# A change to a kernel

A Trainium2 kernel in raw Bass. Each change is traced through the code before it is run; then its result is given, and at the end why.

## The inputs

From the reference program:

~~~python
D_MODEL = 1024
BATCH = 1
SEQ = 512
DEPTH = 2
DEC_BATCH = 8
DEC_SEQ = 8
PAST_LEN = 256
PAGE_SIZE = 128
POOL_WIDTH = D_MODEL // 4
POOL_WINDOWS = (2, 4, 8, 16)
POOL_GROUP_W = POOL_WIDTH // len(POOL_WINDOWS)
POOL_KEEP = max(POOL_WINDOWS) - 1
GMLP_WIDTH = D_MODEL // 4
GMLP_GROUPS = 4
GMLP_GROUP_W = GMLP_WIDTH // GMLP_GROUPS
CHUNK = 128
N_HEADS = 8
HEAD_DIM = 64
N_KV_HEADS = 2
GQA = N_HEADS // N_KV_HEADS
NSA_WIDTH = N_HEADS * HEAD_DIM
ROT_DIM = HEAD_DIM // 4
ROPE_THETA = 500000.0
CMP_LEN = 32
CMP_STRIDE = 16
CMP_HIDDEN = 2 * HEAD_DIM
SEL_LEN = 64
SEL_TOPN = 16
WINDOW = 512
Q_BLOCK = 128
N_EXPERTS = 16
N_EXPERT_GROUPS = 4
EXPERTS_PER_GROUP = N_EXPERTS // N_EXPERT_GROUPS
TOP_K = 2
D_EXPERT = D_MODEL // 4
DN_ALPHA = (2 * DEPTH) ** 0.25
DN_BETA = (8 * DEPTH) ** -0.25
LN_EPS = 1e-5
NEG_INF = -1e30
FORCE = 1e9
IN_SPLITS = (POOL_WIDTH, GMLP_WIDTH, GMLP_WIDTH, NSA_WIDTH, 6 * N_KV_HEADS * HEAD_DIM, 3 * N_HEADS, 3 * D_MODEL)
~~~

The reference program's inputs, by name, type and shape:

~~~text
x_prompt: float32 [1, 512, 1024]
x_sample: float32 [8, 8, 1024]
cache_cmp_kv: float32 [2, 20, 128, 2, 2, 64]
cache_sel_kv: float32 [2, 20, 128, 2, 2, 64]
state_win_kv: float32 [2, 8, 256, 2, 2, 64]
state_pool: float32 [2, 8, 15, 256]
page_table: int32 [8, 2]
w_in: float32 [2, 1024, 5144]
pool_w: float32 [2, 4, 64, 64]
pool_scale: float32 [2, 256]
gmlp_ln_g: float32 [2, 256]
gmlp_ln_b: float32 [2, 256]
gmlp_ws: float32 [2, 4, 128, 128]
gmlp_bs: float32 [2, 4, 128]
cmp_pe: float32 [2, 2, 32, 64]
cmp_w1: float32 [2, 2, 2048, 128]
cmp_b1: float32 [2, 2, 128]
cmp_w2: float32 [2, 2, 128, 64]
w_branch_pool: float32 [2, 256, 1024]
w_branch_gmlp: float32 [2, 256, 1024]
w_branch_nsa: float32 [2, 512, 1024]
w_out: float32 [2, 1024, 1024]
ln1_g: float32 [2, 1024]
ln1_b: float32 [2, 1024]
ln2_g: float32 [2, 1024]
ln2_b: float32 [2, 1024]
w_router: float32 [1024, 16]
b_router: float32 [16]
w_gate: float32 [2, 16, 1024, 256]
w_up: float32 [2, 16, 1024, 256]
w_down: float32 [2, 16, 256, 1024]
~~~

## The kernel

This version passes the check below. Parts that the changes do not touch are left out, as marked.

~~~python
from contextlib import ExitStack
import numpy as np
import concourse.bass as bass
from concourse import mybir
F32 = mybir.dt.float32
F32R = mybir.dt.float32r
I32 = mybir.dt.int32
BF16 = mybir.dt.bfloat16
ALU = mybir.AluOpType
ACT = mybir.ActivationFunctionType
AX = mybir.AxisListType
D, SEQ, L = 1024, 512, 2
B, TS, PAST, PAGE = 8, 8, 256, 128
NS = B * TS
TOK = SEQ + NS
KT_D = D // 128
NT = SEQ // 128
TILES = [128] * NT + [NS]
NTT = len(TILES)
WIN = (2, 4, 8, 16)
KEEP = 15
# ... lines 22 to 32 left out
XC = SEQ + B * PAST + CL
HC = XC // 2
NG = XC // CS
NB = NG - 2
UW = NG
# ... lines 38 to 50 stand in the diff
_S = {}
_at = 0
for _n, _w in [("w2", 128), ("poolw", 256), ("wsT", 512), ("bsT", 256), ("pscale", 2), ("b1", 2), ("wss", 32),
# ... lines 54 to 57 left out
def constants():
    c = np.zeros((128, NCONST), np.float32)
    def put(name, a):
        lo, hi = _C[name]
        a = np.asarray(a, np.float32)
        c[:a.shape[0], lo:hi] = a.reshape(a.shape[0], hi - lo)
    r = np.arange(128)
    put("ident", np.eye(128))
    put("diag", np.where(r[None, :] <= r[:, None], 0.0, NEG))
    pos = np.zeros((NTT, 128), np.float32)
    for i in range(NT):
        pos[i] = i * 128 + r
    pos[NT, :NS] = PAST + r[:NS] % TS
    inv = (1.0 / (np.float32(500000.0) ** (np.arange(8, dtype=np.float32) / np.float32(8)))).astype(np.float32)
# ... lines 72 to 74 left out
    c32 = np.arange(32)
    ok = (c32[None, None] < 31) & (c32[None, None] * CS + CL - 1 <= (np.arange(NT)[None, :, None] * 128 + r[:, None, None]))
# ... lines 77 to 87 left out
    for w in WIN:
        inside = (s <= t) & (s > t - w)
        b0.append(inside / np.minimum(w, t + 1.0) - (s == t))
        bc.append(inside / float(w) - (s == t))
        bp.append((s - 128 > t - w) / float(w))
        sb, sr = np.arange(B * KEEP) // KEEP, np.arange(B * KEEP) % KEEP - KEEP
        bst.append((sb[:, None] == kb[None]) & (sr[:, None] > kt[None] - w))
        bst[-1] = bst[-1] / float(w)
        same = kb[:, None] == kb[None]
        bnew.append((same & (kt[:, None] <= kt[None]) & (kt[:, None] > kt[None] - w)) / float(w) - np.eye(64))
# ... lines 98 to 104 left out
    m, j = np.arange(4)[:, None], np.arange(4)[None]
    put("pairm", np.tile(np.concatenate([j < m, j > m], 1).reshape(-1), (128, 1)))
    put("th", np.tile(128 * np.arange(5), (128, 1)))
    put("chunk", np.tile(np.arange(32), (128, 1)))
    put("gm", s <= t)
    put("gms", (kb[:, None] == kb[None]) & (kt[:, None] <= kt[None]))
    put("blk", (r // 32)[:, None] == np.arange(4)[None])
    put("rowhead", (r % 32 // 8)[:, None] == np.arange(4)[None])
    put("mhalf", np.full((128, NTT), -0.5))
# ... lines 114 to 119 stand in the diff
    put("pad", np.where(r[:, None] < 127, 8192, spare[None]) + 1)
    put("fix", np.tile(np.where(np.arange(32) < 16, np.arange(32), 0), (128, 1)))
    put("e128", np.tile(128 * np.arange(16), (128, 1)))
    gs = np.zeros((64, 2, 128))
# ... lines 124 to 130 left out
class Steps:
    def __init__(self, eng, sem):
        self.eng, self.sem, self.n = eng, sem, 0
    def after(self, ins):
        self.n += 1
        ins.then_inc(self.sem, 1)
        self.eng.wait_ge(self.sem, self.n)
LAYER_NAME = [""]
def sbuf(nc, name, shape, dt):
    return nc.sbuf_tensor(name + LAYER_NAME[0], shape, dt)
def two_types(nc, ctx, name, shape):
    with sbuf(nc, name + "_low", shape, F32R) as low:
        pass
    return ctx.enter_context(sbuf(nc, name, shape, F32)), low
class Ctx:
    pass
def build(nc, io):
    with ExitStack() as ctx:
        k = Ctx()
        k.nc, k.io = nc, io
        LAYER_NAME[0] = ""
        def sb(name, shape, dt=F32):
            return ctx.enter_context(sbuf(nc, name, shape, dt))
        k.sems = []
        k.by_name = {}
        def sem(name):
            if name not in k.by_name:
                k.by_name[name] = ctx.enter_context(nc.semaphore(name))
                k.sems.append(k.by_name[name])
            return k.by_name[name]
        k.sem = sem
        k.const = sb("const", [128, NCONST])
        k.c = {n: k.const[:, lo:hi] for n, (lo, hi) in _C.items()}
        k.x = sb("x", [128, NTT, D])
        k.xT, k.xT_low = two_types(nc, ctx, "xT", [128, KT_D, TOK])
        k.oT, k.oT_low = two_types(nc, ctx, "oT", [128, KT_D, TOK])
        k.pt = sb("page_ids", [1, B * PAST // PAGE], I32)
        k.mk = sb("mask16", [128, 6 * 128], BF16)
        k.rk = sb("count16", [128, 2, 128], BF16)
        k.wr = sb("w_router", [128, KT_D, E])
        k.br = sb("b_router", [128, E])
        k.ps = ctx.enter_context(nc.psum_tensor("ps", [128, 8, 512], F32))
        k.ident = k.c["ident"]
        k.pt_in, k.router_in, k.x_in = sem("page_ids_in"), sem("router_in"), sem("x_in")
        k.x0_in = [sem(f"x0T_in{q}") for q in range(4)]
        k.first_w = [sem(f"z_first_w_in{u}") for u in range(RING_Z)]
        k.sems.clear()
# ... lines 178 to 183 stand in the diff
            k.next_w, k.next_low = two_types(nc, gap, "next_w", [128, AHEAD, 2 * CW])
            k.next_high = gap.enter_context(sbuf(nc, "next_w_high", [128, AHEAD, 2 * CW], F32R))
        dve_s, act_s, pool_s = sem("dve_step"), sem("act_step"), sem("pool_step")
        for l in range(L):
# ... lines 188 to 191 left out
            with ExitStack() as phase:
                def sp(name, shape, dt=F32):
                    return phase.enter_context(sbuf(nc, name, shape, dt))
                k.z = sp("z", [128, NTT, TM])
                k.qT = sp("qT", [128, GQA, SEQ])
                k.qsT = sp("qsT", [128, B, GQA, TS])
                k.KT = sp("KT", [128, 2, SEQ])
                k.KTs = sp("KT_sample", [128, 2, NS])
# ... lines 200 to 214 left out
            k.w_hi, k.w_lo = sem("gate_up_high"), sem("gate_up_low")
# ... lines 216 to 224 left out
class MergeBuffers:
    def __init__(self, k):
        nc, sem = k.nc, k.sem
        with ExitStack() as ctx:
            def sb(name, shape, dt=F32):
                return ctx.enter_context(sbuf(nc, name, shape, dt))
            self.ring, self.ring_low = two_types(nc, ctx, "w_ring", [128, RING_M, 1536])
            self.ring_high = sb("w_high", [128, HRING_M, 1536], F32R)
            self.tanh_gate, self.part = sb("tanh_gate", [128, 2, TOK]), sb("branch_part", [128, TOK])
            assert RING_M * 1536 + HRING_M * 1536 + 3 * TOK >= RING_E * 4096
            self.oT_high = sb("oT_high", [128, KT_D, TOK], F32R)
            self.mT, self.mT_low = two_types(nc, ctx, "mergedT", [128, KT_D, TOK])
            self.mT_high = sb("mergedT_high", [128, KT_D, TOK], F32R)
            self.xT_high = sb("xT_high", [128, KT_D, TOK], F32R)
# ... lines 239 to 244 stand in the diff
        self.x_hi, self.x_lo = sem("x_high_ready"), sem("x_low_ready")
        self.w_hi, self.w_lo = sem("w_high_ready"), sem("w_low_ready")
def front(k):
    nc, io, l, ps, c = k.nc, k.io, k.layer, k.ps, k.c
    sem = k.sem
# ... lines 250 to 254 left out
    x_hi, x_lo, w_hi, w_lo = sem("z_x_high"), sem("z_x_low"), sem("z_w_high"), sem("z_w_low")
    pages_in, const_in, pages_sorted = sem("cmp_pages_in"), sem("constants_in"), sem("cmp_pages_sorted")
    pe_in = sem("cmp_pe_in")
    unit_done, z_done, z_out = sem("z_unit_done"), sem("z_done"), sem("z_out")
# ... lines 259 to 277 left out
    with ExitStack() as ctx:
        st = ctx.enter_context(sbuf(nc, "v_stats", [128, NTT, 6], F32))
        mv = ctx.enter_context(sbuf(nc, "v_mv", [128, NTT, 2], F32))
        rs = ctx.enter_context(sbuf(nc, "v_rstd", [128, NTT], F32))
        bias = ctx.enter_context(sbuf(nc, "cmp_bias", [128, 4], F32))
        gt = ctx.enter_context(sbuf(nc, "gate_tmp", [128, 2, NKV, 3, 4], F32))
        mx = ctx.enter_context(sbuf(nc, "row_max", [128, 3, NKV], F32))
        den = ctx.enter_context(sbuf(nc, "den", [128, 3, NKV], F32))
        rden = ctx.enter_context(sbuf(nc, "den_inverse", [128, 3, NKV], F32))
        mxc = ctx.enter_context(sbuf(nc, "cmp_max", [128, NT, NH], F32))
        wc = ctx.enter_context(sbuf(nc, "cmp_weight", [128, NT, NH], F32))
        xh = k.oT_low
        with ExitStack() as early:
            def se(name, shape, dt=F32):
                return early.enter_context(sbuf(nc, name, shape, dt))
            XT = se("XT", [128, 2, CS // 2, NKV, UW])
            uT = se("uT", [128, 2, TOK])
# ... lines 295 to 297 left out
            pages = [k.qT[:, :, :].rearrange("p i s -> p (i s)").rearrange("p (h v t) -> p h v t", h=NKV, v=2),
                     se("cmp_pages_b", [128, NKV, 2, 512])[:, :, :, :]]
# ... lines 300 to 306 stand in the diff
            k.z_w_in, k.z_split, k.z_done, k.z_units, k.z_results = w_in, (w_hi, w_lo, x_hi, x_lo), z_done, 20, 24
            w1 = se("w1", [128, 2, CS, HID])
            wmT = se("wmT", [128, 4, 128])
            wmsT = se("wmsT", [128, 4, NS])
# ... lines 311 to 315 left out
        with ExitStack() as late:
            def sl(name, shape, dt=F32):
                return late.enter_context(sbuf(nc, name, shape, dt))
# ... lines 319 to 321 left out
            cp = sl("cmp_probs", [128, NT, NH, 32])
# ... lines 323 to 325 left out
        block = ctx.enter_context(nc.Block())
# ... lines 327 to 331 left out
        TH = TOK // 2
# ... lines 333 to 360 left out
        def unit_ended(eng, u):
# ... lines 362 to 365 left out
            else:
                eng.wait_ge(unit_done, (u - DONE) // 4 * 3 + u % 4 + 1)
# ... lines 368 to 372 left out
        def _(sp):
# ... lines 374 to 397 left out
            if l == 0:
                sp.dma_start(k.x[:, 0:NT, :], io["xp"].rearrange("(i p) d -> p i d", p=128)).then_inc(k.x_in, 16)
                sp.dma_start(k.x[0:NS, NT, :], io["xs"]).then_inc(k.x_in, 16)
# ... lines 401 to 405 left out
            for n, (op, os) in enumerate([("o_cmp_p", "o_cmp_s"), ("o_sel_p", "o_sel_s"), ("o_win_p", None)]):
                cols = slice(KV0 + 256 * n, KV0 + 256 * (n + 1))
                sp.dma_start(io[op][l].rearrange("(i p) c -> p i c", p=128), k.z[:, 0:NT, cols]).then_inc(k.stored, 16)
                if os:
                    sp.dma_start(io[os][l], k.z[0:NS, NT, cols]).then_inc(k.stored, 16)
                else:
                    for b in range(B):
                        sp.dma_start(io["o_win_s"][l, b, PAST - TS:PAST, :],
                                       k.z[b * TS:(b + 1) * TS, NT, cols]).then_inc(k.stored, 16)
            sp.wait_ge(z_out, NRES)
            sp.dma_start(io["o_pool_p"][l], k.z[128 - KEEP:128, NT - 1, A0:A0 + 256]).then_inc(k.stored, 16)
            for b in range(B):
                sp.dma_start(io["o_pool_s"][l, b, KEEP - TS:KEEP, :],
                               k.z[b * TS:(b + 1) * TS, NT, A0:A0 + 256]).then_inc(k.stored, 16)
            sp.wait_ge(vn_ready, 1)
            sp.dma_start(io["o_gmlp_s"][l], vn[0:NS, NT, :]).then_inc(vn_stored, 16)
# ... lines 422 to 434 left out
        def _(pool):
            pool.memset(k.z[64:128, NT, :], 0.0).then_inc(z_cleared, 1)
# ... lines 437 to 454 left out
        def project_tensor(pe):
# ... lines 456 to 459 left out
            for u in range(DONE, NU):
                chunk, q = u // 4, u % 4
                if u >= SPLIT:
                    pe.wait_ge(w_lo, u + 1 - SPLIT)
# ... lines 464 to 488 left out
                if q < 3:
                    last.then_inc(unit_done, 1)
# ... lines 491 to 781 left out
        def mix_scalar(act):
# ... lines 783 to 799 left out
            act.copy(k.KTs[:, :, :], ps[:, 1, 0:2 * NS].rearrange("p (u t) -> p u t", u=2)).then_inc(t_out, 1)
# ... lines 801 to 812 left out
        def attend_scalar(act):
# ... lines 814 to 844 left out
            def output(gr):
# ... lines 846 to 854 left out
                act.copy(k.oT[:, 4 + i, 0:SEQ], ps[:, 6 + gr % 2, :]).then_inc(o_out, 1)
# ... lines 856 to 879 left out
        def project_vector(dve):
# ... lines 881 to 900 left out
            def w_low(u):
# ... lines 902 to 904 left out
                rest(wl[:, u % RING, 0:width[u]], w32[:, u % RING, 0:width[u]],
                     wh[:, u % HRING, 0:width[u]]).then_inc(w_lo, 1)
# ... lines 907 to 926 left out
        def mix_vector(dve):
# ... lines 928 to 957 left out
            dve.tensor_tensor(vn[:, :, :], vn[:, :, :],
                              s["vb"].unsqueeze(1).broadcast_to([128, NTT, 256]), ALU.add).then_inc(vn_ready, 1)
# ... lines 960 to 962 left out
            dve.tensor_copy(dT[:, :, SEQ:TOK], ps[:, 4, 0:128].rearrange("p (a t) -> p a t", a=2)).then_inc(d_out, 1)
# ... lines 964 to 1008 left out
            dve.tensor_copy(hrep[:, :, :, :], hid[:, 2:4, 0:32].unsqueeze(2).broadcast_to([128, NKV, 4, 32])).then_inc(hid_ready, 1)
        def attend_vector(dve):
# ... lines 1011 to 1074 left out
            def merge_low(piece):
                m = k.merge
                if piece < FIRST_M:
                    dve.wait_ge(m.w_hi, piece + 1)
                    dve.tensor_tensor(m.first_low[:, piece, :], m.first[:, piece, :], m.first_high[:, piece, :].bitcast(F32),
                                      ALU.subtract).then_inc(m.w_lo, 1)
                    return
                ks = slice(2 * (piece - FIRST_M), 2 * (piece - FIRST_M) + 2)
                dve.wait_ge(m.x_hi, piece - FIRST_M + 1)
# ... lines 1084 to 1107 left out
STATIC = 14
RING_E = 3
PIECES = 4
PW = 4096 // PIECES
EARLY = 3
class Norm:
    def __init__(self, k, name, row, eps, ctx):
        self.k, self.eps = k, eps
        sem = k.sem
# ... lines 1117 to 1129 left out
        k, rows = self.k, TILES[i]
        return dve.bn_stats(self.st[0:rows, i, h, :], k.x[0:rows, i, h * 512:(h + 1) * 512] if src is None else src[h])
    def spread(self, dve, i):
        k, rows = self.k, TILES[i]
# ... lines 1134 to 1137 left out
        rows = TILES[i]
# ... lines 1139 to 1142 left out
        k, rows = self.k, TILES[i]
# ... lines 1144 to 1146 left out
        for h, cols in enumerate(halves):
# ... lines 1148 to 1151 left out
        for h, cols in enumerate(halves):
# ... lines 1153 to 1156 left out
    def transposes(self, pe, i):
        k, rows = self.k, TILES[i]
        if i:
            pe.wait_ge(self.t_out, i)
        for kk in range(KT_D):
            if kk % 4 == 0:
                pe.wait_ge(self.ready, 2 * i + kk // 4 + 1)
            last = pe.transpose(k.ps[:, 6 + kk // 4, kk % 4 * 128:kk % 4 * 128 + rows],
                                k.x[0:rows, i, kk * 128:(kk + 1) * 128], k.ident[0:rows, 0:rows])
        last.then_inc(self.t_done, 1)
    def copies(self, act, i):
        k, rows = self.k, TILES[i]
# ... lines 1169 to 1173 left out
def merge(k):
    nc, io, l, ps = k.nc, k.io, k.layer, k.ps
    sem = k.sem
    RING, HRING = RING_M, HRING_M
    HALF = D // 2
    w_in, wo_in = k.merge.w_in, [sem(f"late_in{n}") for n in range(4)]
    x_hi, x_lo, w_hi, w_lo = k.merge.x_hi, k.merge.x_lo, k.merge.w_hi, k.merge.w_lo
    m_hi, m_lo, wo_hi, wo_lo = sem("merged_high"), sem("merged_low"), sem("late_high_ready"), sem("late_low_ready")
# ... lines 1182 to 1188 stand in the diff
        tg, part, mT, ml, mh = m.tanh_gate, m.part, m.mT, m.mT_low, m.mT_high
        wo32 = k.oT[:, :, 0:HALF]
# ... lines 1191 to 1193 left out
        block = ctx.enter_context(nc.Block())
        TILE_OF = ((0, 1), (2, 3), (4, 5, 6, 7))
        TH = TOK // 2
        HALVES = (slice(0, TH), slice(TH, TOK))
# ... lines 1198 to 1203 left out
        def _(sp):
            for u in range(FIRST_M, NU):
                if u >= RING + FIRST_M:
                    sp.wait_ge(unit_done, u - RING + 1)
# ... lines 1208 to 1210 left out
                else:
                    kk = 2 * (u - NG_)
# ... lines 1213 to 1218 stand in the diff
            sp.wait_ge(unit_done, NU)
            for n in range(RING_E):
                sp.dma_start(k.gu[:, n, :], io["we"][l, n, :, 0:4096]).then_inc(k.gu_in[n], 16)
            for i, rows in enumerate(TILES):
                sp.wait_ge(norm.ready, 2 * i + 2)
                sp.dma_start(io["x1"][i * 128:i * 128 + rows, :], k.x[0:rows, i, :]).then_inc(x1_stored, 16)
                sp.dma_start(io["ys"][i * 128:i * 128 + rows, :], k.x[0:rows, i, :]).then_inc(k.sum_started, 16)
        @block.tensor
        def _(pe):
# ... lines 1228 to 1233 left out
            for u in range(NG_):
                b, base = u % 3, 4 * (u % 2)
                pe.wait_ge(w_lo, u + 1)
                if u >= 2:
                    pe.wait_ge(b_out, u - 1)
                def w(kk):
                    if u < FIRST_M:
# ... lines 1241 to 1253 left out
                last.then_inc(unit_done, 1)
            pe.wait_ge(b_out, NG_)
            for q in range(4):
                u = NG_ + q
                pe.wait_ge(w_lo, u + 1)
# ... lines 1259 to 1265 left out
                last.then_inc(unit_done, 1)
# ... lines 1267 to 1292 left out
        def _(act):
# ... lines 1294 to 1296 left out
            def w_high(u):
                act.wait_ge(w_in[u % RING], 16 * (u // RING + 1))
                if u >= HRING:
                    act.wait_ge(unit_done, u - HRING + 1)
# ... lines 1301 to 1308 left out
            for u in range(NG_):
# ... lines 1310 to 1312 left out
                act.wait_ge(unit_done, u + 1)
# ... lines 1314 to 1337 left out
        def _(dve):
# ... lines 1339 to 1344 left out
            def w_low(u):
                dve.wait_ge(w_hi, u + 1)
                rest(wl[:, u % RING, 0:width[u]], w32[:, u % RING, 0:width[u]], wh[:, u % HRING, 0:width[u]]).then_inc(w_lo, 1)
# ... lines 1348 to 1379 left out
            dve.wait_ge(unit_done, NU)
# ... lines 1381 to 1386 left out
            for i, rows in enumerate(TILES):
                dve.wait_ge(m_done, i + 1)
                xs = k.x[0:rows, i, HALF:D]
                dve.scalar_tensor_tensor(xs, xs, 2 * ALPHA, ps[0:rows, (i + 5) % 6, :], ALU.mult, ALU.add).then_inc(m_out, 1)
                dve.wait_ge(m_out, NTT + i + 1)
                k.dve.after(norm.half_stats(dve, i, 1))
                norm.spread(dve, i)
                norm.normalise(dve, i)
            for q in range(EARLY):
                cols = slice(q * PW, (q + 1) * PW)
                dve.wait_ge(k.w_hi, q + 1)
                dve.tensor_tensor(k.guL[:, 0, cols], k.gu[:, 0, cols], k.guH[0][:, cols].bitcast(F32), ALU.subtract
# ... lines 1399 to 1404 stand in the diff
class Chunk:
    def __init__(self, n, side, half, raw, raw_nth, slot, dslot, d_nth):
        self.n, self.side, self.half = n, side, half
# ... lines 1408 to 1411 left out
def looped_chunk(p, a):
    n, half = p * 2 + (STATIC + a), p + (STATIC + a) // 2
# ... lines 1414 to 1416 left out
def experts(k):
    nc, io, l, ps, c = k.nc, k.io, k.layer, k.ps, k.c
    sem = k.sem
# ... lines 1420 to 1422 left out
    gu_in, dw_in, w_hi, w_lo = k.gu_in, k.dw_in, k.w_hi, k.w_lo
# ... lines 1424 to 1428 left out
    y_stored = [sem("y_stored_a"), sem("y_stored_b")]
    rows_cleared = sem("rows_cleared")
    x_stored = sem("layer_output_stored")
    placed_ready, y_hi, y_lo = sem("placed_ready"), sem("late_high_ready"), sem("late_low_ready")
    sum_done, added = sem("expert_sum_done"), sem("expert_sum_added")
# ... lines 1434 to 1440 stand in the diff
        def so(name, shape, dt=F32):
            return outer.enter_context(sbuf(nc, name, shape, dt))
# ... lines 1443 to 1445 left out
        with ExitStack() as ctx:
            def sb(name, shape, dt=F32):
                return ctx.enter_context(sbuf(nc, name, shape, dt))
            S3 = [128, NTT, E]
            NTAB = MAXCH + 2
            table = sb("slot_table", [128, 2, NTAB + 1], I32)
            idx = [sb("row_idx_a", [128, 1], I32), sb("row_idx_b", [128, 1], I32)]
            odx = [sb("out_idx_a", [128, 1], I32), sb("out_idx_b", [128, 1], I32)]
            xg = [sb("rows_a", [128, D]), sb("rows_b", [128, D])]
            tgt = [sb("gtanh_a", [128, FE]), sb("gtanh_b", [128, FE])]
            h1 = [sb("hid_a", [128, FE]), sb("hid_b", [128, FE])]
            hT = sb("hidT", [128, 2, 128])
            wslot, wcol = sb("slot_weight", [128, NTAB]), sb("chunk_weight", [128, 2])
            cum, cumx = sb("cum", [1, 1]), sb("cum_before", [128, E + 1])
            big, pf = sb("cmpbuf", [1, 32, E]), sb("plan_f", [1, 40])
            with ExitStack() as routing:
                def sr(name, shape, dt=F32):
                    return routing.enter_context(sbuf(nc, name, shape, dt))
# ... lines 1464 to 1474 left out
                sloti, lane, chunkno = (sr(n, [128, 2 * NTT], I32) for n in ("slot_i", "slot_lane_i", "slot_chunk_i"))
# ... lines 1476 to 1480 left out
                unused = sr("slot_unused", [128, 2, NTAB])
# ... lines 1482 to 1489 left out
            def _(sp):
# ... lines 1491 to 1497 left out
                for n in range(RING_E, STATIC + 1):
# ... lines 1499 to 1503 left out
                with sp.Fori(0, pairs(sp)) as p:
                    even, odd, after = looped_chunk(p, 0), looped_chunk(p, 1), looped_chunk(p, 2)
                    e = [sp.value_load(plan[0:1, bass.ds(ch.n, 1)], min_val=0, max_val=E - 1) for ch in (even, odd, after)]
                    gate = sp.value_load(plan[0:1, bass.ds(p + 34, 1)], min_val=STATIC - 1, max_val=STATIC + 10)
# ... lines 1508 to 1512 left out
                    load_gu(after, e[2])
                    sp.wait_ge(dn_done, odd.n - 1)
                    load_dw(odd, e[1])
                n = sp.value_load(plan[0:1, 32:33], min_val=1, max_val=(MAXCH - STATIC) // 2)
                if l < L - 1:
                    sp.wait_ge(gu_done, n * 2 + STATIC)
                    sp.wait_ge(xt_lo, n * 4 + 2 * (STATIC + 1))
                    for u in range(RING_Z):
# ... lines 1521 to 1528 stand in the diff
                        sp.dma_start(k.next_w[:, u, :].rearrange("p (k n) -> p k n", k=2),
                                     io["wtm"][l + 1, 1, :, 2 * u:2 * u + 2, :]).then_inc(k.z_w_in[u], 16)
            @block.tensor
            def _(pe):
# ... lines 1533 to 1535 left out
                for j, rows in enumerate(TILES):
                    out = ps[:, 1, (j + 1) * E:(NTT + 1) * E].rearrange("p (i e) -> p i e", e=E)
                    last = pe.matmul(out, k.rk[0:rows, 1, :], both[0:rows, j, :].unsqueeze(1).broadcast_to([rows, NTT - j, E]),
                                     start=False, stop=(j == NTT - 1), skip_group_check=True)
                last.then_inc(rank_done, 1)
                for a in (1, 0):
                    pe.wait_ge(lanes_ready, 2 - a)
                    for i, rows in enumerate(TILES):
                        n = a * NTT + i
                        for w in range(2):
                            last = pe.matmul(ps[:, 6, 0:NTAB], R[0:rows, n, :], C3[0:rows, n, w, :],
# ... lines 1547 to 1550 left out
                for n in range(2 * NTT):
                    rows = TILES[n % NTT]
                    for w in range(3):
                        last = pe.matmul(ps[:, 7, 0:NTAB], R[0:rows, n, :], CW3[0:rows, n, w, :], start=(n == 0 and w == 0),
# ... lines 1555 to 1561 left out
                def next_rows_t(ch):
                    pe.wait_ge(x_in[1 - ch.side], (ch.half + ch.side + 1) * 16)
                    rows_t(1 - ch.side)
                def gate_up(ch):
                    out = ps[:, GB + ch.side, :]
                    for kk in range(KT_D):
                        if kk % 4 == 0:
                            pe.wait_ge(xt_lo, ch.n * 2 + (kk // 4 + 1))
                        if kk % 2 == 0:
                            pe.wait_ge(w_lo, ch.n * PIECES + (kk // 2 + 1))
# ... lines 1572 to 1611 left out
            def _(act):
# ... lines 1613 to 1615 left out
                act.activation(ex[0:NS, NT, :], ps[0:NS, LOGITS, NT * E:NTT * E], ACT.Exp, scale=-1.0).then_inc(ex_ready, 1)
                def gate_up_high(ch, early=False, begin=0):
# ... lines 1618 to 1620 left out
                    for q in range(begin, PIECES):
                        cols = slice(q * PW, (q + 1) * PW)
                        act.copy(guH[ch.side][:, cols], gu[:, ch.raw, cols]).then_inc(w_hi, 1)
# ... lines 1624 to 1627 left out
                def gate_tanh(ch):
                    act.wait_ge(gu_done, ch.n + 1)
                    act.activation(tgt[ch.side][:, :], ps[:, GB + ch.side, 0:FE], ACT.Tanh, scale=0.5).then_inc(tanh_ready, 1)
# ... lines 1631 to 1633 left out
                def output_copy(ch, early=False):
                    act.wait_ge(dn_done, ch.n + 1)
                    if not early:
                        act.wait_ge(y_stored[ch.side], ch.half * 16)
                    act.copy(y[ch.side][:, 0:512], ps[:, YB, :])
                    act.copy(y[ch.side][:, 512:1024], ps[:, YB + 1, :]).then_inc(y_out, 1)
# ... lines 1640 to 1659 left out
                act.wait_ge(gu_done, count * 2 + STATIC)
                act.wait_ge(y_out, count * 2 + (STATIC - 1))
                act.copy(k.y_high[:, 0, :], y[0][:, :]).then_inc(y_hi, 1)
                act.wait_ge(dn_done, count * 2 + STATIC)
# ... lines 1664 to 1673 left out
            def _(pool):
# ... lines 1675 to 1678 left out
                pool.wait_ge(table_ready, 1)
                def gather(side, at):
                    pool.indirect_dma_start(xg[side][:, :], None, io["x1"], bass.IndirectOffsetOnAxis(at, 0),
# ... lines 1682 to 1688 stand in the diff
                    pool.wait_ge(idx_ready, 1)
                    pool.sem_clear(idx_ready)
                    return dst[:, 0:1]
                for n in range(2):
                    gather(n, table[:, 0, n:n + 1])
                for n in range(2):
# ... lines 1695 to 1707 stand in the diff
                with pool.Fori(0, pairs(pool)) as p:
# ... lines 1709 to 1715 stand in the diff
            @block.vector
            def _(dve):
                step = k.dve.after
                dve.memset(ex[:, :, :], 1.0).then_inc(ex_clear, 1)
                dve.memset(cumx[:, 0:1], 0.0)
                dve.memset(table[:, :, NTAB:NTAB + 1], 8192)
# ... lines 1722 to 1725 left out
                step(dve.tensor_tensor(score[:, :, :], aff[:, :, :], k.br[:, :].unsqueeze(1).broadcast_to(S3), ALU.add))
# ... lines 1727 to 1732 left out
                others, own = gs[:, :, :].unsqueeze(2).broadcast_to(GC), gs[:, :, :].unsqueeze(3).broadcast_to(GC)
# ... lines 1734 to 1736 left out
                step(dve.tensor_tensor(flat, flat, c["pairm"].unsqueeze(1).broadcast_to([128, NTT, 2 * EG * EG]), ALU.mult))
# ... lines 1738 to 1753 left out
                def gate_up_low(ch, pieces=(0, 1, 2, 3)):
                    for q in pieces:
                        cols = slice(q * PW, (q + 1) * PW)
                        dve.wait_ge(w_hi, ch.n * PIECES + (q + 1))
                        dve.tensor_tensor(guL[:, ch.slot, cols], gu[:, ch.raw, cols], guH[ch.side][:, cols].bitcast(F32),
                                          ALU.subtract).then_inc(w_lo, 1)
# ... lines 1760 to 1763 left out
                dve.tensor_tensor(t1[:, :, :], ranks, c["e128"].unsqueeze(1).broadcast_to(S3), ALU.add)
                step(dve.tensor_reduce(nov[:, :], over4[:, :, :], AX.X, ALU.add))
                step(dve.tensor_tensor_scan(cumx[:, 1:E + 1], c["ones"][:, 0:E], nov[:, :], 0.0, ALU.mult, ALU.add))
                step(dve.scalar_tensor_tensor(basev[:, :], cumx[:, 0:E], 128.0, c["over"], ALU.mult, ALU.add))
# ... lines 1768 to 1776 left out
                step(dve.tensor_scalar(lane[:, :], sloti[:, :], 127, None, ALU.bitwise_and))
                step(dve.tensor_tensor(C3[:, :, 2, :], chunkno[:, :].unsqueeze(2).broadcast_to([128, n2, NTAB]),
                                       c["chunk"][:, 0:NTAB].unsqueeze(1).broadcast_to([128, n2, NTAB]), ALU.is_equal))
                dve.tensor_scalar(C3[:, :, 0, :], C3[:, :, 2, :], c["row1"], None, ALU.mult)
                dve.tensor_tensor(C3[:, :, 1, :], C3[:, :, 2, :], c["tile128"].unsqueeze(2).broadcast_to([128, n2, NTAB]), ALU.mult)
                for a in (1, 0):
                    dve.tensor_tensor(R[:, a * NTT:(a + 1) * NTT, :],
                                      lane[:, a * NTT:(a + 1) * NTT].unsqueeze(2).broadcast_to([128, NTT, 128]),
                                      c["lane"].unsqueeze(1).broadcast_to([128, NTT, 128]), ALU.is_equal).then_inc(lanes_ready, 1)
                gate_up_low(fixed_chunk(0), (EARLY,))
                dve.wait_ge(table_done, 1)
                t = ps[:, 6, 0:NTAB]
                pads = c["pad"].rearrange("p (w c) -> p w c", w=2)
                step(dve.scalar_tensor_tensor(unused[:, 0, :], t, 0.0, pads[:, 0, :], ALU.is_equal, ALU.mult))
                dve.scalar_tensor_tensor(table[:, 0, 0:NTAB], t, -1.0, unused[:, 0, :], ALU.add, ALU.add).then_inc(table_ready, 1)
                step(dve.tensor_tensor(pick[:, :, :, :], oh[:, :, :, :], aff[:, :, :].unsqueeze(1).broadcast_to([128, 2, NTT, E]),
                                       ALU.mult))
                step(dve.tensor_reduce(v[:, 0:2, :], pick[:, :, :, :], AX.X, ALU.add))
                step(dve.tensor_tensor(v[:, 2, :], v[:, 0, :], v[:, 1, :], ALU.add))
                step(dve.reciprocal(v[:, 2, :], v[:, 2, :]))
# ... lines 1797 to 1802 stand in the diff
                    if w < 2:
                        step(dve.tensor_tensor(rest[:, :, :], (wt if w == 0 else rest)[:, :, :], w16[:, w, :, :], ALU.subtract))
                for w in range(3):
                    last = dve.tensor_tensor(CW3[:, :, w, :], C3[:, :, 2, :],
                                             w16[:, w, :, :].rearrange("p a i -> p (a i)").unsqueeze(2).broadcast_to([128, n2, NTAB]),
                                             ALU.mult)
                last.then_inc(split_ready, 1)
                def plan_chunks():
                    chunk = c["chunk"][0:1, :]
                    step(dve.tensor_scalar(pf[:, 0:32], chunk, 16.0, None, ALU.subtract))
                    step(dve.tensor_tensor(big[0:1, :, :], cumx[0:1, 1:E + 1].unsqueeze(1).broadcast_to([1, 32, E]),
                                           pf[:, 0:32].unsqueeze(2).broadcast_to([1, 32, E]), ALU.is_le))
                    step(dve.tensor_reduce(pf[:, 0:32], big[0:1, :, :], AX.X, ALU.add))
                    step(dve.tensor_scalar(pf[:, 0:32], pf[:, 0:32], float(E - 1), None, ALU.min))
                    step(dve.tensor_tensor(pf[:, 0:32], pf[:, 0:32], c["fix"][0:1, :], ALU.add))
# ... lines 1818 to 1822 left out
                    step(dve.tensor_copy(pf[:, 34:40], c["pairgate"][0:1, :]))
# ... lines 1824 to 1829 left out
                def hidden(ch, weight):
                    tg = tgt[ch.side][:, :]
                    dve.wait_ge(tanh_ready, ch.n + 1)
                    dve.scalar_tensor_tensor(tg, tg, 1.0, ps[:, GB + ch.side, 0:FE], ALU.add, ALU.mult).then_inc(silu_ready, 1)
                    dve.wait_ge(silu_ready, ch.n + 1)
                    dve.scalar_tensor_tensor(h1[ch.side][:, :], tg, weight, ps[:, GB + ch.side, FE:2 * FE], ALU.mult, ALU.mult
# ... lines 1836 to 1838 left out
                step(dve.tensor_copy(wslot[:, :], ps[:, 7, 0:NTAB]))
                for n in range(STATIC):
# ... lines 1841 to 1846 left out
                with dve.Fori(0, count) as p:
                    for a in range(2):
# ... lines 1849 to 1853 left out
                        dve.tensor_copy(wcol[:, a:a + 1], wslot[:, bass.ds(p * 2 + (STATIC + a), 1)]).then_inc(wcol_ready, 1)
                        dve.wait_ge(wcol_ready, p * 2 + (a + 1))
                        hidden(ch, wcol[:, a:a + 1])
                for a in range(2):
                    last = dve.tensor_copy(k.place_of[:, a:a + 1], table[:, 1, bass.ds(count * 2 + (STATIC - 2 + a), 1)])
                step(last)
# ... lines 1860 to 1866 stand in the diff
                dve.tensor_tensor(k.y_low[:, 0, :], y[0][:, :], k.y_high[:, 0, :].bitcast(F32), ALU.subtract).then_inc(y_lo, 1)
                for h in range(2):
                    cols = slice(h * 512, (h + 1) * 512)
# ... lines 1870 to 1880 left out
        with ExitStack() as ctx:
            block = ctx.enter_context(nc.Block())
            @block.gpsimd
            def _(pool):
                for i in range(NTT):
                    norm.rstd(pool, i)
                n = pool.value_load(plan[0:1, 32:33], min_val=1, max_val=(MAXCH - STATIC) // 2)
                for a in range(2):
                    pool.wait_ge(x_in[a], n * 16 + 16 * (STATIC // 2 + 2 - a))
# ... lines 1890 to 1893 left out
            def _(dve):
                def x_low(i):
                    dve.wait_ge(next_x_hi, 4 + i + 1)
                    cols = rows_of[i]
                    dve.tensor_tensor(k.xT_low[:, :, cols], k.xT[:, :, cols], k.oT_low[:, :, cols].bitcast(F32),
                                      ALU.subtract).then_inc(next_x_lo, 1)
                for i, rows in enumerate(TILES):
                    src = None
# ... lines 1902 to 1908 stand in the diff
                        norm.half_stats(dve, i, 0)
                        dve.wait_ge(added, 2 * i + 2)
                    else:
# ... lines 1912 to 1915 left out
                    k.dve.after(norm.half_stats(dve, i, 1, src))
# ... lines 1917 to 1923 left out
            def _(pe):
                def first_results(i):
                    cols, out = rows_of[i], ps[0:TILES[i], i, 0:CW]
# ... lines 1927 to 1937 left out
                def expert_sum(i):
# ... lines 1939 to 1943 left out
                    for h in range(2):
                        out, cols = ps[0:rows, sum_bank(i, h), :], slice(h * 512, (h + 1) * 512)
                        for a in range(2):
                            place = k.placed[:, a, rows_of[i]]
                            pe.matmul(out, place, k.y_high[:, a, cols], start=(a == 0), stop=False)
# ... lines 1949 to 1954 stand in the diff
                pe.wait_ge(y_lo, SPLITS + 3)
                expert_sum(0)
                for i in range(NTT):
# ... lines 1958 to 1966 left out
            def _(act):
                if l < L - 1:
                    for i in range(NTT):
                        norm.copies(act, i)
                        act.wait_ge(norm.t_out, i + 1)
                        act.copy(k.oT_low[:, :, rows_of[i]], k.xT[:, :, rows_of[i]]).then_inc(next_x_hi, 1)
                    act.wait_ge(k.z_done, k.z_results + NTT)
            @block.sync
            def _(sp):
                if l == L - 1:
                    for i, rows in enumerate(TILES):
                        sp.wait_ge(norm.ready, 2 * i + 2)
                        out = io["y_p"][i * 128:(i + 1) * 128, :] if i < NT else io["y_s"]
# ... lines 1980 to 2027 left out
    def put(name, v):
        lo, hi = _S[name]
        s[:, :v.shape[1], lo:hi] = v.reshape(L, v.shape[1], hi - lo)
# ... lines 2031 to 2048 left out
def kernel(**inputs):
# ... lines 2050 to 2053 left out
    io = {n: nc.dram_tensor("in_" + n, v.shape, mybir.dt.from_np(v.dtype), kind="ExternalInput").ap() for n, v in arrays.items()}
    for n, shape in _OUTS:
        io[n] = nc.dram_tensor("out_" + n, shape, F32, kind="ExternalOutput").ap()
    io["x1"] = nc.dram_tensor("x1_rows", (TOK, D), F32).ap()
    io["ys"] = nc.dram_tensor("expert_rows", (SLOTS, D), F32).ap()
# ... lines 2059 to 2067 left out
~~~

## The check

Each version is built for the chip and then run in the instruction-level simulator with its race detector on. The run must end, and the outputs must be finite and agree with the reference within bounds. A version can fail by a data race, a semaphore race, a deadlock, NaN or inf, wrong values, a read of memory that it has not written, or a refusal by the build. The simulator fills memory that was never written with NaN and refuses most reads of bytes that still belong to an earlier tile.

## Change 1, to the kernel above

~~~diff
--- before.py
+++ after.py
@@ -38,13 +38,14 @@
 LOGITS = 4
 MAXCH = 24
 SLOTS = MAXCH * 128
+SECOND = 1024
 _C = {}
 _at = 0
 for _n, _w in [("ident", 128), ("diag", 128), ("cos", NTT * 8), ("sin", NTT * 8), ("cm", NT * 32), ("cneg", NT * 32),
                ("newneg", 2 * 64), ("scneg", 2 * 128), ("bcur0", 4 * 128), ("bcur", 4 * 128), ("bprev", 4 * 128),
                ("bst", 4 * 64), ("bnew", 4 * 64), ("tri", 128), ("ones", 128), ("pairm", 32), ("th", 5),
                ("chunk", 32), ("gm", 128), ("gms", 64), ("blk", 4), ("rowhead", 4), ("mhalf", NTT), ("gsel", 256), ("lane", 128), ("row1", 1), ("tile128", 2 * NTT),
-               ("pad", 2 * (MAXCH + 2)), ("e128", 16), ("over", 16), ("fix", 32), ("pairgate", 6)]:
+               ("pad", 2 * (MAXCH + 2)), ("e128", 16), ("over", 16), ("fix", 32), ("pairgate", 6), ("side", 32)]:
     _C[_n] = (_at, _at + _w)
     _at += _w
 NCONST = _at
@@ -114,6 +115,7 @@
     put("lane", np.tile(r, (128, 1)))
     put("row1", r + 1)
     put("tile128", np.tile(128 * (np.arange(2 * NTT) % NTT), (128, 1)))
+    put("side", np.tile(np.arange(32) % 2 * SECOND, (128, 1)))
     put("pairgate", np.tile(np.where(np.arange(6) == 0, STATIC - 1, STATIC + 2 * np.arange(6)), (128, 1)))
     put("over", np.tile(128 * (15 - np.arange(16)), (128, 1)))
     spare = np.concatenate([np.zeros(MAXCH + 2), TOK + np.arange(MAXCH + 2)])
@@ -178,6 +180,7 @@
         with ExitStack() as tail:
             k.y_high, k.y_low, k.placed = [tail.enter_context(sbuf(nc, name, shape, F32R)) for name, shape in
                                            [("y_high", [128, 2, D]), ("y_low", [128, 2, D]), ("placed", [128, 2, TOK])]]
+            k.x_second = tail.enter_context(sbuf(nc, "x_second", [128, NTT, D], F32))
             k.place_of = tail.enter_context(sbuf(nc, "place_of", [128, 2], F32))
         with ExitStack() as gap:
             gap.enter_context(sbuf(nc, "below_next_w", [128, 13520], F32))
@@ -239,6 +242,7 @@
             with ExitStack() as first:
                 self.first, self.first_low = two_types(nc, first, "first_w", [128, FIRST_M, 1280])
             self.norm = Norm(k, "ln1", 0, 4 * EPS, ctx)
+            self.zeros = sb("zeros", [128, 512])
         tail = self.mT_high[:, 3:8, :].rearrange("p a t -> p (a t)")
         self.first_high = tail[:, 0:FIRST_M * 1280].rearrange("p (u n) -> p u n", u=FIRST_M)
         self.w_in = [sem(f"w_in{n}") for n in range(RING_M)]
@@ -300,7 +304,7 @@
             rt = vn[:, :, :].rearrange("p i c -> p (i c)").rearrange("p (a c) -> p a c", a=4)
             with ExitStack() as rings:
                 if l == 0:
-                    rings.enter_context(sbuf(nc, "below_z_w", [128, 1500], F32))
+                    rings.enter_context(sbuf(nc, "below_z_w", [128, 1460], F32))
                     k.z_ring, k.z_ring_low = two_types(nc, rings, "z_w_ring", [128, RING, 2 * CW])
                     k.z_ring_high = rings.enter_context(sbuf(nc, "z_w_high_part", [128, HRING, 2 * CW], F32R))
             w32, wl, wh = k.z_ring, k.z_ring_low, k.z_ring_high
@@ -1182,7 +1186,7 @@
     unit_done, g_ready, b_out, merged = sem("unit_done"), sem("gate_ready"), sem("branch_out"), sem("merged")
     m_done, m_out, x1_stored = sem("mix_product_done"), sem("mix_product_out"), sem("x1_stored")
     k.x1_stored, k.lg_done = x1_stored, sem("logits_done")
-    k.sum_started = sem("sum_rows_started")
+    k.sum_started, zeros_ready = sem("sum_rows_started"), sem("zeros_ready")
     with ExitStack() as ctx:
         m = k.merge
         w32, wl, wh, xh, oh = m.ring, m.ring_low, m.ring_high, m.xT_high, m.oT_high
@@ -1213,6 +1217,12 @@
                     sp.dma_start(dst.rearrange("p (k n) -> p k n", k=2), io["wo"][l, :, kk:kk + 2, 0:HALF]
                                  ).then_inc(w_in[u % RING], 16)
             sp.wait_ge(unit_done, NG_)
+            sp.wait_ge(zeros_ready, 1)
+            for h in range(2):
+                cols = slice(h * 512, (h + 1) * 512)
+                sp.dma_start(io["ys"][SECOND:SECOND + SEQ, cols].rearrange("(i p) d -> p i d", p=128),
+                             m.zeros[:, :].unsqueeze(1).broadcast_to([128, NT, 512])).then_inc(k.sum_started, 16)
+                sp.dma_start(io["ys"][SECOND + SEQ:SECOND + TOK, cols], m.zeros[0:NS, :]).then_inc(k.sum_started, 16)
             for q in range(4):
                 sp.dma_start(wo32[:, 2 * q:2 * q + 2, :], io["wo"][l, :, 2 * q:2 * q + 2, HALF:D]).then_inc(wo_in[q], 16)
             norm.load(sp)
@@ -1399,6 +1409,7 @@
                                   ).then_inc(k.w_lo, 1)
         @block.gpsimd
         def _(pool):
+            pool.memset(m.zeros[:, :], 0.0).then_inc(zeros_ready, 1)
             for i in range(NTT):
                 norm.rstd(pool, i)
 RING_M, HRING_M, FIRST_M = 4, 3, 2
@@ -1434,7 +1445,7 @@
     rows_of = [slice(i * 128, i * 128 + rows) for i, rows in enumerate(TILES)]
     next_hi, next_lo, next_x_hi, next_x_lo = k.z_split
     xs_in = [sem(f"late_in{i}") for i in range(NTT)]
-    XS = [32] * 4 + [16]
+    XS = [48] * 4 + [32]
     SPLITS = 4
     split_ready, wslot_done, wcol_ready = sem("weights_split"), sem("slot_weights_done"), sem("chunk_weight_ready")
     with ExitStack() as outer:
@@ -1521,8 +1532,10 @@
                         first_weights(k, sp, l + 1, u)
                 for a in range(2):
                     sp.wait_ge(y_stored[a], n * 16 + 16 * (STATIC // 2 - 1))
+                sp.wait_ge(w_lo, n * (2 * PIECES) + PIECES * (STATIC + 1))
                 for i, rows in enumerate(TILES):
                     sp.dma_start(k.x[0:rows, i, :], io["ys"][i * 128:i * 128 + rows, :]).then_inc(xs_in[i], 16)
+                    sp.dma_start(k.x_second[0:rows, i, :], io["ys"][SECOND + i * 128:SECOND + i * 128 + rows, :]).then_inc(xs_in[i], 16)
                 if l < L - 1:
                     sp.wait_ge(dn_done, n * 2 + STATIC)
                     for u in range(AHEAD):
@@ -1682,7 +1695,7 @@
                                             bounds_check=TOK - 1, oob_is_err=False).then_inc(x_in[side], 16)
                 def scatter(side, at):
                     pool.indirect_dma_start(io["ys"], bass.IndirectOffsetOnAxis(at, 0), y[side][:, :], None,
-                                            bounds_check=TOK + NTAB, oob_is_err=False, compute_op=ALU.add
+                                            bounds_check=SECOND + TOK + NTAB, oob_is_err=False, compute_op=ALU.add
                                             ).then_inc(y_stored[side], 16)
                 def looked_up(dst, which, at):
                     pool.tensor_copy(dst[:, :], table[:, which, bass.ds(at, 1)]).then_inc(idx_ready, 1)
@@ -1695,13 +1708,13 @@
                     pool.wait_ge(xt_done, n + 1)
                     gather(n, table[:, 0, n + 2:n + 3])
                 pool.wait_ge(table_ready, 2)
-                pool.wait_ge(k.sum_started, 16 * NTT)
+                pool.wait_ge(k.sum_started, 16 * (NTT + 4))
                 for n in range(STATIC - 2):
                     pool.wait_ge(xt_done, n + 3)
                     gather(n % 2, table[:, 0, n + 4:n + 5])
                     pool.wait_ge(y_out, n + 1)
-                    if n:
-                        pool.wait_ge(y_stored[(n - 1) % 2], 16 * ((n + 1) // 2))
+                    if n >= 2:
+                        pool.wait_ge(y_stored[n % 2], 16 * (n // 2))
                     scatter(n % 2, table[:, 1, n:n + 1])
                 pool.wait_ge(xt_done, STATIC + 1)
                 gather(0, table[:, 0, STATIC + 2:STATIC + 3])
@@ -1709,7 +1722,7 @@
                     for a in range(2):
                         ago, ch = looped_chunk(p, a - 2), looped_chunk(p, a)
                         pool.wait_ge(y_out, ago.n + 1)
-                        pool.wait_ge(y_stored[1 - a], p * 16 + 16 * (STATIC // 2 - 1 + a))
+                        pool.wait_ge(y_stored[a], p * 16 + 16 * (STATIC // 2 - 1))
                         scatter(a, looked_up(odx[a], 1, p * 2 + (STATIC + a - 2)))
                         pool.wait_ge(xt_done, ch.n + 2)
                         gather(1 - a, looked_up(idx[1 - a], 0, p * 2 + (STATIC + a + 3)))
@@ -1797,6 +1810,7 @@
                 step(dve.tensor_scalar(v[:, 2, :], v[:, 2, :], 0.5 / ALPHA, None, ALU.mult))
                 step(dve.tensor_tensor(wt[:, :, :], v[:, 0:2, :], v[:, 2, :].unsqueeze(1).broadcast_to([128, 2, NTT]), ALU.mult))
                 step(dve.scalar_tensor_tensor(unused[:, 1, :], t, 0.0, pads[:, 1, :], ALU.is_equal, ALU.mult))
+                step(dve.tensor_tensor(unused[:, 1, :], unused[:, 1, :], c["side"][:, 0:NTAB], ALU.add))
                 dve.scalar_tensor_tensor(table[:, 1, 0:NTAB], t, -1.0, unused[:, 1, :], ALU.add, ALU.add).then_inc(table_ready, 1)
                 for w in range(3):
                     step(dve.tensor_copy(w16[:, w, :, :], (wt if w == 0 else rest)[:, :, :]))
@@ -1860,7 +1874,7 @@
                 dve.wait_ge(gu_done, count * 2 + STATIC)
                 for a in range(2):
                     for i, rows in enumerate(TILES):
-                        last = dve.tensor_scalar(k.placed[:, a, rows_of[i]], c["lane"][:, 0:rows], float(128 * i),
+                        last = dve.tensor_scalar(k.placed[:, a, rows_of[i]], c["lane"][:, 0:rows], float(128 * i + SECOND * a),
                                                  k.place_of[:, a:a + 1], ALU.add, ALU.is_equal)
                 last.then_inc(placed_ready, 1)
                 dve.wait_ge(y_hi, SPLITS + 1)
@@ -1902,7 +1916,9 @@
                     if l < L - 1:
                         dve.wait_ge(xs_in[i], XS[i])
                         for h in range(2):
-                            x = k.x[0:rows, i, h * 512:(h + 1) * 512]
+                            cols = slice(h * 512, (h + 1) * 512)
+                            x, second = k.x[0:rows, i, cols], k.x_second[0:rows, i, cols]
+                            k.dve.after(dve.tensor_tensor(x, x, second, ALU.add))
                             dve.wait_ge(sum_done, 2 * i + h + 1)
                             dve.tensor_tensor(x, x, ps[0:rows, sum_bank(i, h), :], ALU.add).then_inc(added, 1)
                         dve.wait_ge(added, 2 * i + 1)
@@ -1949,6 +1965,7 @@
                             last = pe.matmul(out, place, k.y_low[:, a, cols], start=False, stop=(a == 1 and l < L - 1))
                         if l == L - 1:
                             pe.wait_ge(xs_in[i], XS[i])
+                            pe.matmul(out, k.ident[0:rows, 0:rows], k.x_second[0:rows, i, cols], start=False, stop=False)
                             last = pe.matmul(out, k.ident[0:rows, 0:rows], k.x[0:rows, i, cols], start=False, stop=True)
                         last.then_inc(sum_done, 1)
                 pe.wait_ge(placed_ready, 1)
~~~

### Trace

1. Hunks in order.
 - `SECOND = 1024` and constant `side` (32 floats, 128 bytes per partition in `const`). `put("side")` gives 0 for even columns and 1024 for odd ones.
 - `x_second` [128, 5, 1024] F32 is placed in `tail`, before `place_of`.
 - `m.zeros` [128, 512] is allocated in MergeBuffers after `self.norm`.
 - `below_z_w` goes from 1500 to 1460 floats.
 - `zeros_ready` is new. SP waits on it and stores zeros to `ys` rows 1024 to 1599, four DMAs on `sum_started`. Pool memsets `m.zeros`.
 - `XS` rises by 16 per tile. SP gains a `w_lo` wait and loads `x_second`.
 - The scatter bound becomes SECOND+TOK+NTAB. Pool waits for `sum_started` 16*9, and the `y_stored` waits move to the same side.
 - `unused[:, 1, :]` gains `side`; `placed` gains `SECOND * a`.
 - DVE adds `x_second` in layer 0; PE adds it in layer 1.

2. Index arithmetic. TOK=576 and NTAB=26. A used slot has t = token+1, so the table holds token + side. An unused slot holds 8192 + side, above the bound 1024+576+26=1626, so it is skipped. On lane 127 the spare row is 576+c+side, at most 576+25+1024=1625, inside the bound and inside SLOTS=3072. Even spare rows end at 601, below 1024. All values are exact in fp32.

3. Do two scatters in flight touch the same rows? Chunk n uses side n%2 and column n. The Trainium skill warns that an accumulating DMA beside another access of the same bytes loses writes. Even chunks touch rows 0..601 and odd chunks rows 1024..1625, so opposite sides are disjoint. Same side, n=2: the wait is `y_stored[0] >= 16`, one scatter. n=11: `y_stored[1] >= 80`, five scatters (1,3,5,7,9). Loop at p=0: `>= 96`, six per side from twelve static scatters. At p=1: 112, seven. `if n >= 2` covers every same-side predecessor.

4. Does the last pair match? `place_of` reads column count*2+12+a, of parity a, so it holds token + 1024*a. `placed` compares lane + 128*i + 1024*a. These agree, and the spare values never equal a token row.

5. Are the semaphore totals right? `sum_started` gets five row stores plus two zero stores for each of two halves: 9*16=144, which is the Pool wait. `late_in0..3` already carry 16 from merge's `wo_in`, then two loads: 48. `late_in4` has 32. Both match `XS`.

6. Are the zero rows complete? Rows 1024..1535 come from the broadcast source and 1536..1599 from `zeros[0:NS]`, over both column halves. A repeated source is allowed here; a repeated destination is forbidden. All 576 rows read into `x_second` are initialised.

7. Does `x_second` lie over live bytes? If `tail` and the expert rings share a base, `y_high`, `y_low` and `placed` take 20992 bytes and `x_second` runs to 41472, inside three raw gate-up slots of 16384. SP now waits for `w_lo >= n*8 + 60`, all 2n+15 chunks of four pieces. Each DVE low split waits for the ACT high split, so both splits have finished reading the raw slots. `gap` starts 54080 bytes up, above the tail.

8. `place_of` moves 20480 bytes. It is written after DVE's loop. The loop's split lines are left out; if DVE has split chunk 2n+14 by then, both splits have finished with the raw slots. No printed line contradicts that.

9. New operands. The PE matmul takes F32 `ident` and F32 `x_second` like its neighbour, in the same group before `stop=True`, after the `XS` wait. The DVE add has two SBUF inputs at partition 0; `k.dve.after` orders it before the PSUM add. The added `unused` step is inside `step`, so the table write sees it.

10. `below_z_w`: the ring moves down 160 bytes relative to the base, while `const` grows 128. The neighbours are left out, so no total can be formed.

11. Who else owns the bytes of `m.zeros`? `first_w` is entered on `first`, an ExitStack that closes before `self.norm = Norm(...)`. Addresses are handed out as a stack, as `two_types` relies on when it closes `_low` and reuses its place. So Norm begins at the start of `first_w`, and `zeros` follows Norm. `first_w` covers 2*1280*4 = 10240 bytes per partition. Norm's sizes are in lines left out; the printed uses show `st` (5*2*6 floats, 240 bytes), small per-tile statistics and rows fetched by `norm.load`. Two D-wide rows would be 8192, about 8.5 KiB in all, and `zeros` would then start about 1.7 KiB before the end of `first_w`.

12. When is `first_w` live? `merge_low` writes `m.first_low` in the attention phase, and PE's `w(kk)` branch `if u < FIRST_M` is where units 0 and 1 choose other weights. Norm's own fill is guarded: `norm.load(sp)` comes after `sp.wait_ge(unit_done, NG_)`. The memset is not: `pool.memset(m.zeros[:, :], 0.0).then_inc(zeros_ready, 1)` is Pool's first instruction in the merge block with no wait before it. SP's wait for `unit_done` guards the reader of `zeros`, not this writer. Engines run in parallel without semaphores, so nothing orders the memset against PE's reads of piece 1.

13. Is the end of `zeros`' life guarded? The four zero DMAs signal only `sum_started`, whose one printed wait is Pool's, late in `experts`. Earlier `sum_started` DMAs read the persistent `k.x`, so a late wait did no harm. `zeros` is in a region handed to later buffers, and DVE's opening memsets in `experts` wait for no `sum_started`. Which buffer lies there is left out.

14. Weighing. Routing arithmetic, scatter waits, counts and the `w_lo` guard all close. The new scratch does not: it is reused memory written with no wait at its start and released with no wait at its end. The first is met at the opening of merge in layer 0, against PE's reads of the early weights; the second comes in `experts`. Both depend on Norm's unprinted size or later layout, so doubt remains. The forecast is a data race on `m.zeros`' bytes.

Verdict before the run: it fails with a data race (chance of passing: 40 in 100).

### Result

The version failed with a data race.

~~~text
RaceCondition: Single-core race (core 0)
READ(first_w_low) without proper synchronization with prior op WRITE(zeros) which is Pool instruction #31, but this READ is only synchronized with Pool instructions through #30.
Prior Instruction I-5908 :  PL Memset out=[dt.float32@zeros_set:[[512, 128], [1, 512]]] mode=Const constant=0  update:S[zeros_ready]++1
Current Instruction I-3572 :  PE Matmult out=[dt.float32@ps_set+2048:[[4096, 128], [1, 288]]] in=[dt.float32r@xT_high_set+3456:[[4608, 128], [1, 288]], dt.float32r@first_w_low_set+2048:[[2560, 128], [1, 128]]] start_tensor_calc=False stop_tensor_calc=False tile_size=(128, 128) tile_position=(0, 0) 
~~~

## Trying a fix

Step 12 found it: Pool's memset #31 of `zeros` has no wait, while PE still reads `first_w_low`. Counted in elements, offset 2048 is 1280 + 768, in unit 1. The memset needs the `unit_done` wait that guards `norm.load`; step 13's release needs SP to wait for 64 on `sum_started`.

~~~diff
--- before.py
+++ after.py
@@ -1228,4 +1228,5 @@
             norm.load(sp)
             sp.wait_ge(unit_done, NU)
+            sp.wait_ge(k.sum_started, 64)
             for n in range(RING_E):
                 sp.dma_start(k.gu[:, n, :], io["we"][l, n, :, 0:4096]).then_inc(k.gu_in[n], 16)
@@ -1410,4 +1411,5 @@
         @block.gpsimd
         def _(pool):
+            pool.wait_ge(unit_done, NG_)
             pool.memset(m.zeros[:, :], 0.0).then_inc(zeros_ready, 1)
             for i in range(NTT):
~~~

All units that read `first_w` end before the memset. The four zero stores give exactly 64 before SP loads `k.gu`; the five row stores come after that wait, so Pool's 144 still holds. Neither wait makes a cycle: PE's units do not need `zeros`, and the stores wait for those units and Pool's memset. The remaining risk is a fault hidden behind this one, chiefly `x_second` over expert buffers in left-out lines. That weighs moderately against a pass. Chance of passing: 70 in 100.

The patched version passed the check.

The run confirms the cure for the reported race; the patched version was not run on a chip. Waiting for `NG_` adds more order than needed: units 0 and 1 alone read `first_w_low`, so a wait for `FIRST_M` would order the reported pair, and the memset gives up its overlap with the later units. "needs SP to wait for 64" is not shown: no message named the end of `zeros`' life, and no run tested that hunk alone.

## Why change 1 failed

A write into reused bytes must be ordered after the last access to what they held before; here that was PE's read of `first_w_low`. Before the change, the printed fill of Norm's buffers in the reused region, `norm.load(sp)`, came behind SP's `unit_done` wait.

On a chip the missing wait would harm: engines run in parallel without a semaphore, so zeros would replace weights before PE reads them (not run).

The trace in hindsight. The forecast was right, and for the real cause: steps 11 and 12 decided it.

Steps 2 and 3 are false in one number: "even spare rows end at 601" and "even chunks touch rows 0..601". The last even column is 24, so the end is 576+24=600; the ranges stay disjoint. Step 11's "about 8.5 KiB" disagrees with its "about 1.7 KiB": 8192+240=8432 bytes leaves 1808, while 8.5 KiB would leave 1536.

Steps 7, 8, 10, 11 and 13 rested on left-out lines; the message settles step 11's overlap. The patched version guards the end of `zeros` that step 13 found open, so its pass does not tell whether the second fault that step 14 expected in `experts` was there.

To carry over. When a change adds a buffer in memory reused from a closed stack, check that its first writer, not only its reader, is ordered after the last access to the old bytes.
